# Re-splitting the expert-gather ring between the u and v streams (six slots each), with the projection staging buffers and early-gather waits adjusted to match

A Trainium2 kernel in raw Bass, reviewed for correctness before it was run.

## The reference

~~~python
import jax
import jax.numpy as jnp
from jax import lax
import numpy as np
D_MODEL = 1024
BATCH = 1
SEQ = 1024
DEPTH = 1
DEC_BATCH = 1
DEC_SEQ = 32
PAST_LEN = 512
CHUNK = 64
NORM_EPS = 1e-6
ML_HEADS = 4
ML_HEAD_DIM = 128
ML_WIDTH = ML_HEADS * ML_HEAD_DIM
SWA_HEADS = 8
SWA_KV_HEADS = 2
SWA_GROUP = SWA_HEADS // SWA_KV_HEADS
SWA_HEAD_DIM = 64
SWA_WIDTH = SWA_HEADS * SWA_HEAD_DIM
SWA_KV_WIDTH = SWA_KV_HEADS * SWA_HEAD_DIM
WINDOW = 128
WINDOW_CHUNKS = WINDOW // CHUNK
ROPE_THETA = 500000.0
ROPE_DIM = SWA_HEAD_DIM // 4
MIX_WIDTH = ML_WIDTH + SWA_WIDTH
IN_SPLITS = (ML_WIDTH, 2 * ML_WIDTH, 3 * ML_WIDTH, 4 * ML_WIDTH, 4 * ML_WIDTH + ML_HEADS, 4 * ML_WIDTH + 2 * ML_HEADS, 4 * ML_WIDTH + 2 * ML_HEADS + SWA_WIDTH, 4 * ML_WIDTH + 2 * ML_HEADS + SWA_WIDTH + SWA_KV_WIDTH)
IN_COLS = 4 * ML_WIDTH + 2 * ML_HEADS + SWA_WIDTH + 2 * SWA_KV_WIDTH
PEER_HEADS = 8
N_KEYS = 128
N_EXPERTS = N_KEYS * N_KEYS
PEER_TOPK = 16
PEER_KEY_DIM = 256
PEER_HALF = PEER_KEY_DIM // 2
PEER_BLOCK = 128
kernel_name = "hymba_mlstm_swa_peer_stream_step"
def rmsnorm(x, w):
    xf = x.astype(jnp.float32)
    y = xf * lax.rsqrt(jnp.mean(xf * xf, axis=-1, keepdims=True) + NORM_EPS)
    return (y * w.astype(jnp.float32)).astype(x.dtype)
def head_rmsnorm(h, w):
    B, T, H, Dh = h.shape
    hf = h.astype(jnp.float32)
    y = hf * lax.rsqrt(jnp.mean(hf * hf, axis=-1, keepdims=True) + NORM_EPS)
    return y.reshape(B, T, H * Dh) * w.astype(jnp.float32)
def rope(x, pos):
    half = ROPE_DIM // 2
    inv = ROPE_THETA ** (-jnp.arange(half, dtype=jnp.float32) * 2.0 / ROPE_DIM)
    ang = pos.astype(jnp.float32)[:, None] * inv[None, :]
    cos = jnp.cos(ang)[:, None, :]
    sin = jnp.sin(ang)[:, None, :]
    xf = x.astype(jnp.float32)
    x1 = xf[..., :half]
    x2 = xf[..., half:ROPE_DIM]
    out = jnp.concatenate([x1 * cos - x2 * sin, x2 * cos + x1 * sin, xf[..., ROPE_DIM:]], axis=-1)
    return out.astype(x.dtype)
def mlstm_chunk(carry, inp):
    c, n, m = carry
    q, k, v, ig, lf = inp
    L = q.shape[2]
    b = jnp.cumsum(lf, axis=-1)
    causal = jnp.tril(jnp.ones((L, L), dtype=bool))
    logd = jnp.where(causal, b[..., :, None] - b[..., None, :] + ig[..., None, :], -jnp.inf)
    m_inter = b + m[..., None]
    m_t = jnp.maximum(m_inter, jnp.max(logd, axis=-1))
    dmat = jnp.exp(logd - m_t[..., None])
    w_inter = jnp.exp(m_inter - m_t)
    qk = jnp.einsum('bhtd,bhsd->bhts', q, k) * dmat
    num = w_inter[..., None] * jnp.einsum('bhed,bhtd->bhte', c, q) + jnp.einsum('bhts,bhse->bhte', qk, v)
    den = w_inter * jnp.einsum('bhd,bhtd->bht', n, q) + jnp.sum(qk, axis=-1)
    h = num / jnp.maximum(jnp.abs(den), jnp.exp(-m_t))[..., None]
    b_last = b[..., -1]
    logw = b_last[..., None] - b + ig
    m_new = jnp.maximum(b_last + m, jnp.max(logw, axis=-1))
    w_s = jnp.exp(logw - m_new[..., None])
    decay = jnp.exp(b_last + m - m_new)
    c_new = decay[..., None, None] * c + jnp.einsum('bhs,bhse,bhsd->bhed', w_s, v, k)
    n_new = decay[..., None] * n + jnp.einsum('bhs,bhsd->bhd', w_s, k)
    return (c_new, n_new, m_new), h
def mlstm_scan(q, k, v, ig, lf, c0, n0, m0, chunk_len):
    f32 = jnp.float32
    B, T, H, Dh = q.shape
    nc = T // chunk_len
    def to_chunks(a):
        a = a.astype(f32).reshape((B, nc, chunk_len) + a.shape[2:])
        return jnp.moveaxis(jnp.moveaxis(a, 3, 2), 1, 0)
    carry0 = (c0.astype(f32), n0.astype(f32), m0.astype(f32))
    (c, n, m), h = lax.scan(mlstm_chunk, carry0, (to_chunks(q), to_chunks(k), to_chunks(v), to_chunks(ig), to_chunks(lf)))
    h = jnp.swapaxes(jnp.moveaxis(h, 0, 1), 2, 3).reshape(B, T, H, Dh)
    return h, c, n, m
def sink_softmax(s, sinks):
    sk = sinks.astype(jnp.float32).reshape(SWA_KV_HEADS, SWA_GROUP, 1, 1)
    mx = jnp.maximum(jnp.max(s, axis=-1, keepdims=True), sk)
    p = jnp.exp(s - mx)
    return p / (jnp.sum(p, axis=-1, keepdims=True) + jnp.exp(sk - mx))
def swa_prompt(q, k, v, sinks):
    B, S = q.shape[:2]
    nc = S // CHUNK
    scale = SWA_HEAD_DIM ** -0.5
    qc = q.reshape(B, nc, CHUNK, SWA_KV_HEADS, SWA_GROUP, SWA_HEAD_DIM)
    pad = ((0, 0), (WINDOW, 0), (0, 0), (0, 0))
    kp = jnp.pad(k, pad).reshape(B, nc + WINDOW_CHUNKS, CHUNK, SWA_KV_HEADS, SWA_HEAD_DIM)
    vp = jnp.pad(v, pad).reshape(B, nc + WINDOW_CHUNKS, CHUNK, SWA_KV_HEADS, SWA_HEAD_DIM)
    kw = jnp.concatenate([kp[:, j:j + nc] for j in range(WINDOW_CHUNKS + 1)], axis=2)
    vw = jnp.concatenate([vp[:, j:j + nc] for j in range(WINDOW_CHUNKS + 1)], axis=2)
    key_chunk = jnp.arange(nc)[:, None] - WINDOW_CHUNKS + (jnp.arange(WINDOW + CHUNK) // CHUNK)[None, :]
    valid = (key_chunk >= 0)[None, :, None, None, None, :]
    s = jnp.einsum('bctkgd,bcskd->bckgts', qc, kw).astype(jnp.float32) * scale
    s = jnp.where(valid, s, -jnp.inf)
    p = sink_softmax(s, sinks).astype(v.dtype)
    o = jnp.einsum('bckgts,bcskd->bctkgd', p, vw)
    return o.reshape(B, S, SWA_WIDTH)
def swa_sample(q, k_all, v_all, sinks):
    B, T = q.shape[:2]
    scale = SWA_HEAD_DIM ** -0.5
    qg = q.reshape(B, T, SWA_KV_HEADS, SWA_GROUP, SWA_HEAD_DIM)
    s = jnp.einsum('btkgd,bskd->bkgts', qg, k_all).astype(jnp.float32) * scale
    p = sink_softmax(s, sinks).astype(v_all.dtype)
    o = jnp.einsum('bkgts,bskd->btkgd', p, v_all)
    return o.reshape(B, T, SWA_WIDTH)
def peer(xblocks, w_q, sub_keys_1, sub_keys_2, expert_u, expert_v):
    def block(xb):
        TB = xb.shape[0]
        q = (xb @ w_q).reshape(TB, PEER_HEADS, PEER_KEY_DIM)
        s1 = jnp.einsum('thd,nd->thn', q[..., :PEER_HALF], sub_keys_1)
        s2 = jnp.einsum('thd,nd->thn', q[..., PEER_HALF:], sub_keys_2)
        t1, i1 = lax.top_k(s1, PEER_TOPK)
        t2, i2 = lax.top_k(s2, PEER_TOPK)
        cand = (t1[..., :, None] + t2[..., None, :]).reshape(TB, PEER_HEADS, PEER_TOPK * PEER_TOPK)
        cidx = (i1[..., :, None] * N_KEYS + i2[..., None, :]).reshape(TB, PEER_HEADS, PEER_TOPK * PEER_TOPK)
        top, sel = lax.top_k(cand, PEER_TOPK)
        idx = jnp.take_along_axis(cidx, sel, axis=-1)
        g = jax.nn.softmax(top.astype(jnp.float32), axis=-1).astype(xb.dtype)
        u = jnp.take(expert_u, idx, axis=0)
        a = jax.nn.gelu(jnp.einsum('thkd,td->thk', u, xb), approximate=False)
        ve = jnp.take(expert_v, idx, axis=0)
        return jnp.einsum('thk,thkd->td', g * a, ve)
    return lax.map(block, xblocks)
def layer(x, pos, prompt, k_cache, v_cache, c0, n0, m0,
          norm_mix_w, w_in, mlstm_if_bias, mlstm_norm_w, swa_sinks, w_out,
          norm_ffn_w, peer_w_q, peer_sub_keys_1, peer_sub_keys_2, peer_u, peer_v):
    f32 = jnp.float32
    B, T, _ = x.shape
    h = rmsnorm(x, norm_mix_w)
    proj = h @ w_in
    mq, mk, mv, mo, mi, mf, sq, sk, sv = jnp.split(proj, IN_SPLITS, axis=-1)
    mshape = (B, T, ML_HEADS, ML_HEAD_DIM)
    gate = jnp.concatenate([mi, mf], axis=-1).astype(f32) + mlstm_if_bias.astype(f32)
    ig = gate[..., :ML_HEADS]
    lf = jax.nn.log_sigmoid(gate[..., ML_HEADS:])
    if prompt:
        c0 = jnp.zeros((B, ML_HEADS, ML_HEAD_DIM, ML_HEAD_DIM), f32)
        n0 = jnp.zeros((B, ML_HEADS, ML_HEAD_DIM), f32)
        m0 = jnp.zeros((B, ML_HEADS), f32)
        chunk_len = CHUNK
    else:
        chunk_len = T
    hm, c_new, n_new, m_new = mlstm_scan(mq.reshape(mshape), mk.reshape(mshape) * (ML_HEAD_DIM ** -0.5), mv.reshape(mshape), ig, lf, c0, n0, m0, chunk_len)
    hm = jax.nn.sigmoid(mo) * head_rmsnorm(hm, mlstm_norm_w).astype(x.dtype)
    q = rope(sq.reshape(B, T, SWA_HEADS, SWA_HEAD_DIM), pos)
    k = rope(sk.reshape(B, T, SWA_KV_HEADS, SWA_HEAD_DIM), pos)
    v = sv.reshape(B, T, SWA_KV_HEADS, SWA_HEAD_DIM)
    if prompt:
        hs = swa_prompt(q, k, v, swa_sinks)
        k_win = k[:, -WINDOW:]
        v_win = v[:, -WINDOW:]
    else:
        k_all = jnp.concatenate([k_cache.astype(k.dtype), k], axis=1)
        v_all = jnp.concatenate([v_cache.astype(v.dtype), v], axis=1)
        hs = swa_sample(q, k_all, v_all, swa_sinks)
        k_win = k_all[:, -WINDOW:]
        v_win = v_all[:, -WINDOW:]
    x = x + jnp.concatenate([hm, hs], axis=-1) @ w_out
    h2 = rmsnorm(x, norm_ffn_w)
    blocks = h2.reshape(B * T // PEER_BLOCK, PEER_BLOCK, D_MODEL) if prompt else h2
    x = x + peer(blocks, peer_w_q, peer_sub_keys_1, peer_sub_keys_2, peer_u, peer_v).reshape(B, T, D_MODEL)
    return x, k_win, v_win, c_new, n_new, m_new
def setup_inputs(seed: int = 0) -> dict:
    key = jax.random.key(seed)
    ks = jax.random.split(key, 24)
    f32 = jnp.float32
    def nrm(k, shape, scale):
        return scale * jax.random.normal(k, shape, f32)
    x_prompt = nrm(ks[0], (BATCH, SEQ, D_MODEL), 1.0)
    x_sample = nrm(ks[1], (DEC_BATCH, DEC_SEQ, D_MODEL), 1.0)
    cache_swa_k = nrm(ks[2], (DEPTH, DEC_BATCH, WINDOW, SWA_KV_HEADS, SWA_HEAD_DIM), 1.0)
    cache_swa_v = nrm(ks[3], (DEPTH, DEC_BATCH, WINDOW, SWA_KV_HEADS, SWA_HEAD_DIM), 1.0)
    state_mlstm_c = nrm(ks[4], (DEPTH, DEC_BATCH, ML_HEADS, ML_HEAD_DIM, ML_HEAD_DIM), 0.05)
    state_mlstm_n = nrm(ks[5], (DEPTH, DEC_BATCH, ML_HEADS, ML_HEAD_DIM), 0.1)
    state_mlstm_m = nrm(ks[6], (DEPTH, DEC_BATCH, ML_HEADS), 1.0)
    norm_mix_w = 1.0 + nrm(ks[7], (DEPTH, D_MODEL), 0.02)
    w_in = nrm(ks[8], (DEPTH, D_MODEL, IN_COLS), D_MODEL ** -0.5)
    i_bias = nrm(ks[9], (DEPTH, ML_HEADS), 0.1)
    f_bias = 3.0 + jnp.linspace(0.0, 3.0, ML_HEADS, dtype=f32) + nrm(ks[10], (DEPTH, ML_HEADS), 0.1)
    mlstm_if_bias = jnp.concatenate([i_bias, f_bias], axis=-1)
    mlstm_norm_w = 1.0 + nrm(ks[11], (DEPTH, ML_WIDTH), 0.02)
    swa_sinks = nrm(ks[12], (DEPTH, SWA_HEADS), 0.5)
    w_out = nrm(ks[13], (DEPTH, MIX_WIDTH, D_MODEL), MIX_WIDTH ** -0.5)
    norm_ffn_w = 1.0 + nrm(ks[14], (DEPTH, D_MODEL), 0.02)
    peer_w_q = nrm(ks[15], (DEPTH, D_MODEL, PEER_HEADS * PEER_KEY_DIM), D_MODEL ** -0.5)
    peer_sub_keys_1 = nrm(ks[16], (DEPTH, N_KEYS, PEER_HALF), PEER_HALF ** -0.5)
    peer_sub_keys_2 = nrm(ks[17], (DEPTH, N_KEYS, PEER_HALF), PEER_HALF ** -0.5)
    peer_u = nrm(ks[18], (DEPTH, N_EXPERTS, D_MODEL), D_MODEL ** -0.5)
    peer_v = nrm(ks[19], (DEPTH, N_EXPERTS, D_MODEL), 0.5)
    norm_final_w = 1.0 + nrm(ks[20], (D_MODEL,), 0.02)
    return {"x_prompt": x_prompt, "x_sample": x_sample,
            "cache_swa_k": cache_swa_k, "cache_swa_v": cache_swa_v,
            "state_mlstm_c": state_mlstm_c, "state_mlstm_n": state_mlstm_n, "state_mlstm_m": state_mlstm_m,
            "norm_mix_w": norm_mix_w, "w_in": w_in, "mlstm_if_bias": mlstm_if_bias, "mlstm_norm_w": mlstm_norm_w,
            "swa_sinks": swa_sinks, "w_out": w_out, "norm_ffn_w": norm_ffn_w,
            "peer_w_q": peer_w_q, "peer_sub_keys_1": peer_sub_keys_1, "peer_sub_keys_2": peer_sub_keys_2,
            "peer_u": peer_u, "peer_v": peer_v, "norm_final_w": norm_final_w}
def reference(x_prompt, x_sample, cache_swa_k, cache_swa_v, state_mlstm_c, state_mlstm_n, state_mlstm_m,
              norm_mix_w, w_in, mlstm_if_bias, mlstm_norm_w, swa_sinks, w_out, norm_ffn_w,
              peer_w_q, peer_sub_keys_1, peer_sub_keys_2, peer_u, peer_v, norm_final_w):
    pos_p = jnp.arange(x_prompt.shape[1], dtype=jnp.int32)
    pos_s = PAST_LEN + jnp.arange(x_sample.shape[1], dtype=jnp.int32)
    xp = x_prompt
    xs = x_sample
    kp_l, vp_l, cp_l, np_l, mp_l = [], [], [], [], []
    ks_l, vs_l, cs_l, ns_l, ms_l = [], [], [], [], []
    for l in range(DEPTH):
        w = (norm_mix_w[l], w_in[l], mlstm_if_bias[l], mlstm_norm_w[l], swa_sinks[l], w_out[l],
             norm_ffn_w[l], peer_w_q[l], peer_sub_keys_1[l], peer_sub_keys_2[l], peer_u[l], peer_v[l])
        xp, kp, vp, cp, npv, mp = layer(xp, pos_p, True, None, None, None, None, None, *w)
        xs, ksn, vsn, csn, nsn, msn = layer(xs, pos_s, False, cache_swa_k[l], cache_swa_v[l],
                                            state_mlstm_c[l], state_mlstm_n[l], state_mlstm_m[l], *w)
        kp_l.append(kp); vp_l.append(vp); cp_l.append(cp); np_l.append(npv); mp_l.append(mp)
        ks_l.append(ksn); vs_l.append(vsn); cs_l.append(csn); ns_l.append(nsn); ms_l.append(msn)
    y_prompt = rmsnorm(xp, norm_final_w)
    y_sample = rmsnorm(xs, norm_final_w)
    new_swa_k_prompt = jnp.stack(kp_l, axis=0)
    new_swa_v_prompt = jnp.stack(vp_l, axis=0)
    new_mlstm_c_prompt = jnp.stack(cp_l, axis=0)
    new_mlstm_n_prompt = jnp.stack(np_l, axis=0)
    new_mlstm_m_prompt = jnp.stack(mp_l, axis=0)
    new_swa_k_sample = jnp.stack(ks_l, axis=0)
    new_swa_v_sample = jnp.stack(vs_l, axis=0)
    new_mlstm_c_sample = jnp.stack(cs_l, axis=0)
    new_mlstm_n_sample = jnp.stack(ns_l, axis=0)
    new_mlstm_m_sample = jnp.stack(ms_l, axis=0)
    return (y_prompt, y_sample,
            new_swa_k_prompt, new_swa_v_prompt, new_mlstm_c_prompt, new_mlstm_n_prompt, new_mlstm_m_prompt,
            new_swa_k_sample, new_swa_v_sample, new_mlstm_c_sample, new_mlstm_n_sample, new_mlstm_m_sample)
_drawn_inputs = setup_inputs
def setup_inputs(seed=0):
    import zlib
    import numpy as np
    out = dict(_drawn_inputs(seed))
    spreads = {}
    factors = {'swa_sinks': 8.0, 'norm_final_w': 2.951}
    for name, (base, spread) in spreads.items():
        noise = np.random.default_rng([zlib.crc32(name.encode()), seed]).standard_normal(out[name].shape)
        drawn = base * np.exp(spread * noise) if base else spread * noise
        out[name] = jnp.asarray(drawn.astype(out[name].dtype))
    for name, factor in factors.items():
        out[name] = (out[name] * factor).astype(out[name].dtype)
    return out
~~~

## The kernel before

This version passed the check below.

Parts that the change does not touch are left out, as marked.

~~~python
from contextlib import ExitStack
import concourse.bass as bass
import numpy as np
from concourse import mybir
F32 = mybir.dt.float32
U32 = mybir.dt.uint32
I32 = mybir.dt.int32
ALU = mybir.AluOpType
ACT = mybir.ActivationFunctionType
AX = mybir.AxisListType
P = 128
D = 1024
DC = D // P
SEQ = 1024
DEC = 32
PAST = 512
MH, MD = 4, 128
MW = MH * MD
QH, KVH, HD = 8, 2, 64
GRP = QH // KVH
WIN = 128
CHUNK = 64
ROT = 8
THETA = 500000.0
COLS = 4 * MW + 2 * MH + QH * HD + 2 * KVH * HD
PH, NK, TOPK = 8, 128, 16
QC = 2 * PH
EPS = 1e-6
BIG = 1e30
LOW = -3.0e38
TILES = 1 + SEQ // P
SAMPLE = TILES - 1
OFF_Q, OFF_K, OFF_O = 0, MW, 2 * MW
OFF_G = 3 * MW
OFF_SQ = OFF_G + 2 * MH
OFF_SK = OFF_SQ + QH * HD
OFF_SV = OFF_SK + KVH * HD
PJ = OFF_SV + KVH * HD
PC = [(c, min(512, COLS - c)) for c in range(0, COLS, 512)]
NC_ = len(PC)
SUB = 32
NU = 5
NV = 7
GROUPS = 2 * (SEQ // SUB + 1)
FIRST = 4
AGAIN = 288
ORDER = [0, 1, 2, 3, 5, 6, 7, SAMPLE, FIRST]
AT_S, AT_LAST = TILES - 2, TILES - 1
PE_AT = [("qk_transpose", 0, 5), ("gate_sums", 0, 11), ("spread_max", 0, 15), ("products", 0, 21), ("outer", 0, 25),
         ("attn_transpose", 0, 33), ("attn_scores", 0, 37), ("probs_transpose", 0, 46), ("attn_out", 0, 50), ("final_weights", 0, 51),
         ("cat_transpose", 0, 54)]
PE_AT += [("out_proj", i, 58 + i // 2) for i in range(8)] + [("h2_transpose", 0, 72)]
PE_AT += [("query", i, 75 + i) for i in range(16)] + [("score_keys", i, 91 + i) for i in range(4)]
ACT_AT = [("softplus", 0, 7), ("qk_copy", 0, 8), ("decay_matrix", 0, 17), ("decay_weights", 0, 19), ("state_part", 0, 23),
          ("squares", 0, 27), ("order_heads", 0, 31), ("attn_copy", 0, 35), ("softmax_exp", 0, 43), ("probs_copy", 0, 48),
          ("cat_copy", 0, 56), ("norm_root", 0, 68), ("h2_copy", 0, 74)]
ACT_AT += [("query_copy", i, 79 + 4 * i) for i in range(4)]
DVE_AT = [("gates", 0, 5), ("qk_copy", 0, 9), ("running_max", 0, 13), ("decay_args", 0, 17), ("decay_weights", 0, 19),
          ("mlstm_out", 0, 25), ("new_state", 0, 27), ("rotate", 0, 29), ("mlstm_cat", 0, 31), ("attn_copy", 0, 35),
          ("softmax_max", 0, 39), ("softmax_max", 1, 40), ("softmax_args", 0, 41), ("softmax_sum", 0, 46), ("probs_copy", 0, 48),
          ("concat", 0, 52), ("finish", 0, 53), ("cat_copy", 0, 56), ("residual", 0, 66), ("normalise", 0, 70), ("h2_copy", 0, 74)]
EARLY_END = 57
EARLY_AT = ((10, 0), (14, 2), (20, 4), (24, 6), (32, 7), (36, 9), (46, 11), (50, 14), (54, 15), (EARLY_END, 16))
UNITS = [(c, m) for c in range(3) for m in range(1, FIRST)]
BEHIND = len(UNITS)
UNITS += [(3, 1), (4, 1), (5, 1), (3, 2), (3, 3), (4, 2), (4, 3), (5, 2), (5, 3)]
UNIT_PE = {-16: 10, -14: 11, -12: 12, -10: 13, -8: 14, -6: 15, -4: 16, -2: 17}
UNIT_ACT = {-12: 10, -7: 12, 1: 14, 3: 16}
UNIT_DVE = {-11: 11, -4: 13, 1: 15, 4: 17}
UNIT_PO = [n % 6 for n in range(BEHIND)] + [4, 5, 6, 7, 8, 9, 4, 5, 6]
def rows_of(m):
    return DEC if m == SAMPLE else P
def window(m):
    return 8 * TOPK * (m - 1) - 50
def slot_of(m, r):
    if m == 1:
        return -4 + r * 85 // 100
    if m == 2:
        return 78 + r * 120 // 100
    if m == 3:
        return 206 + r * 85 // 100 if r < 51 else 263 + (r - 51) * 56 // 100
    if m == 4:
        return 390 + r * 60 // 100
    if m == SAMPLE:
        return window(m) + 16 + r * 106 // 100
    return window(m) + r * 124 // 100
def keep_at(m):
    return 8 * TOPK * m - 52
def project_at(n, c, half):
    return AGAIN + 2 * (((n - FIRST) * NC_ + c) * 2 + half) - (2 * 2 * (NC_ - 2) if n == AT_LAST else 0)
def chunks_until(n):
    return NC_ * n if n <= AT_S else NC_ * (n - 1) + 2
def copies_until(n):
    return 3 * n if n <= AT_S else 3 * (n - 1) + 1
def p_landed(m):
    return 64 * m if m < FIRST else 64 * (m - 1) + 16
def by_slot(table):
    out = {}
    for m in range(1, TILES):
        for s, i, r in table:
            out.setdefault(slot_of(m, r), []).append((s, i, m))
    return out
def by_chunk(table):
    out = {}
    for s, i, r in table:
        if r < EARLY_END:
            out.setdefault(next(h for a, h in EARLY_AT if r < a), []).append((s, i, 0))
    return out
def stored(b, n):
    return 16 * sum(x == b for x in UNIT_PO[:n])
def program(nc, x_prompt, x_sample, cache_k, cache_v, st_c, st_n, st_m, norm_mix_w, w_in, if_bias, mnorm_w, sinks,
            w_out, norm_ffn_w, w_q, keys_1, keys_2, peer_u, peer_v, norm_final_w, rot_tab,
            y, kp, vp, cp, np_, mp, ks, vs, cs, ns, ms):
    xp_d = x_prompt.rearrange("a s d -> (a s) d")
    xs_d = x_sample.rearrange("a s d -> (a s) d")
    u_d = peer_u.rearrange("a e d -> (a e) d")
    v_d = peer_v.rearrange("a e d -> (a e) d")
    proj_d = nc.dram_tensor("proj_scratch", (TILES * P, COLS), F32, kind="Internal").ap()
    def x_rows(m):
        return xs_d if m == SAMPLE else xp_d[m * P:(m + 1) * P, :]
    def row0(m):
        return 0 if m == SAMPLE else (m + 1) * P
    with ExitStack() as ctx:
        def sb(name, shape, dt=F32):
            return ctx.enter_context(nc.sbuf_tensor(name, shape, dt))
        def sem(name):
            return ctx.enter_context(nc.semaphore(name))
        weights = sb("weights", [P, DC * 2 * PH * NK + DC * D])
        win_s = [weights[:, DC * c0:DC * (c0 + w)].rearrange("p (k c) -> p k c", k=DC) for c0, w in PC]
        wout_s = weights[:, 0:DC * D].rearrange("p (k c) -> p k c", k=DC)
        wq_s = weights[:, DC * D:].rearrange("p (k c) -> p k c", k=DC)
        ring = sb("ring", [P, NU + NV, D])
        pj = sb("pj", [P, PJ])
        xt = [sb(f"xt{i}", [P, D]) for i in range(2)]
        ch = [sb(f"ch{i}", [P, D]) for i in range(2)]
        reg = sb("reg", [P, 2052])
        qkT = reg[:, 0:1024].rearrange("p (h t) -> p h t", h=8)
        junk = reg[:, 512:1024].rearrange("p (h e) -> p h e", h=MH)
        dT = reg[:, 1024:1536].rearrange("p (h t) -> p h t", h=MH)
        num = reg[:, 1536:2052].rearrange("p (h e) -> p h e", h=MH)
        rows = reg[0:MH, 1536:1920].rearrange("p (a t) -> p a t", a=3)
        rt = reg[:, 1024:1024 + 4 * (QH + KVH) * ROT].rearrange("p (i h r) -> p i h r", i=4, r=ROT)
        qr = reg[:, 0:512].rearrange("p (j g d) -> p j g d", j=GRP, g=KVH)
        qTs = reg[:, 512:1024].rearrange("p (j t) -> p j t", j=GRP)
        sm = reg[:, 0:2048].rearrange("p (h s) -> p h s", h=QH)
        t8 = reg[:, 0:1024].rearrange("p (k t) -> p k t", k=DC)
        qrow = reg[:, 1024:1536]
        pT = pj[:, 0:2048].rearrange("p (h b t) -> p h b t", h=QH, b=2)
        qT = pj[:, 0:2048].rearrange("p (c t) -> p c t", c=QC)
        vx = sb("vx", [P, MH, 129])
        ct = sb("ct", [P, MH, 129])
        mb = sb("mb", [P, MH])
        mrow = sb("mrow", [MH, 1])
        ktw = sb("ktw", [P, 2 * P])
        vprev = sb("vprev", [P, P])
        sc = sb("sc", [P, QC, NK])
        rot = sb("rot", [P, 2 * ROT])
        g8 = sb("g8", [P, 8])
        gab = sb("gab", [P, 3, MH])
        lf = sb("lf", [P, 2, MH])
        acol = sb("acol", [P, MH])
        bsum = sb("bsum", [P, 8])
        ea = sb("ea", [P, 12])
        ex = sb("ex", [P, 12])
        d4 = sb("d4", [P, 6, MH])
        s8 = sb("s8", [P, 6, QH])
        nr = sb("nr", [P, 4])
        nr1 = sb("nr1", [P, 4, 3])
        nmw = sb("nmw", [P, DC])
        t2 = sb("t2", [P, 2, TOPK])
        i2 = sb("i2", [P, 2, TOPK], U32)
        co = sb("co", [P, 2, TOPK, TOPK])
        cand = co[:, 0]
        i2f = sb("i2f", [P, 2, TOPK])
        top = sb("top", [P, 3, TOPK])
        sel = sb("sel", [P, TOPK], U32)
        ij = sb("ij", [P, 2, TOPK], U32)
        r2 = sb("r2", [P, 2, TOPK])
        idx = sb("idx", [P, 4, TOPK], U32)
        ntop = sb("ntop", [P, 3])
        ew = sb("ew", [P, TOPK])
        ez = sb("ez", [P, 2])
        dots = sb("dots", [P, 2, TOPK])
        gl = sb("gl", [P, TOPK])
        coef = sb("coef", [P, 2, TOPK])
        wk = sb("wk", [P, 2, TOPK, SUB])
        part = sb("part", [P, D])
        yr = sb("yr", [P, 3])
        ident = sb("ident", [P, P])
        triu = sb("triu", [P, P])
        rept = sb("rept", [P, SUB])
        dmask = sb("dmask", [P, P])
        ones = sb("ones", [P, 1])
        wmask = sb("wmask", [P, 2 * P])
        iota_i = sb("iota_i", [P, TOPK], I32)
        iota = sb("iota", [P, TOPK])
        bias8 = sb("bias8", [P, 8])
        sink8 = sb("sink8", [P, QH])
        mnw = sb("mnw", [P, MH])
        ffw = sb("ffw", [SUB + DC, P])
        kT = sb("kT", [P, 2, NK])
        epsc = sb("epsc", [P, 1])
        x1 = [ring[:, b, :] for b in range(2)]
        tail = DC * COLS
        hT1 = [a.rearrange("p (k t) -> p k t", k=DC) for a in (ring[:, 2, :], weights[:, tail:tail + D], ch[1][:, :], xt[1][:, :])]
        wout_first = [ring[:, 4 + 4 * b:8 + 4 * b, :].rearrange("p a d -> p (a d)").rearrange("p (k c) -> p k c", k=DC) for b in range(2)]
        wq_first = [ring[:, 4 + 2 * b:6 + 2 * b, :].rearrange("p a d -> p (a d)").rearrange("p (k c) -> p k c", k=DC) for b in range(4)]
        x1_again = reg[:, 1024:2048]
        hT1_again = [a.rearrange("p (k t) -> p k t", k=DC) for a in (reg[:, 0:1024], weights[:, tail:tail + D])]
        po_again = weights[:, tail + D:tail + D + 512]
        stash = pj[:, 0:QC * NK]
        po = [sc[:, 4 * b:4 * b + 4, :].rearrange("p c k -> p (c k)") for b in range(4)]
        po += [a[:, h * 512:h * 512 + 512] for a in (part, ring[:, NU + 5, :], ring[:, NU + 6, :]) for h in range(2)]
        first = [pj[:, 0:512], pj[:, 512:1024], vx[:, :, 0:MD], pj[:, 1024:1536], pj[:, 1536:2048], pj[:, 2048:PJ]]
        keys_in = ch[1][:, 0:2 * P]
        mn4 = ch[1][0:MH, 2 * P:3 * P]
        nm8 = ch[1][0:DC, 3 * P:4 * P]
        mx = ctx.enter_context(nc.psum_tensor("mx", [P, 4, 512], F32))
        h2p = ctx.enter_context(nc.psum_tensor("h2p", [P, D], F32))
        acc = ctx.enter_context(nc.psum_tensor("acc", [P, D], F32))
        pbank = [acc[:, c % 2 * 512:c % 2 * 512 + PC[c][1]] for c in range(NC_)]
        unit_bank = [acc[:, 0:512], acc[:, 512:1024]]
        pbank_again = [mx[:, 2 + c % 2, 0:PC[c][1]] for c in range(NC_)]
        bcol, blast = mx[:, 0, 0:4], mx[:, 0, 4:8]
        gcol, glast = mx[:, 0, 8:12], mx[:, 0, 12:16]
        brow, arow = mx[0:MH, 0, 16:144], mx[0:MH, 0, 144:272]
        const_in, pool_const, const_ready = sem("const_in"), sem("pool_const"), sem("const_ready")
        nmw_in, keys_landed, nmw_transposed, nmw_ready = sem("nmw_in"), sem("keys_landed"), sem("nmw_transposed"), sem("nmw_ready")
        win_in, x1_in, x1_again_in = [sem(f"win_in{c}") for c in range(NC_)], [sem("x1_in0"), sem("x1_in1")], sem("x1_again_in")
        rms1_ready, rinv1_ready, h1_transposed = sem("rms1_ready"), sem("rinv1_ready"), sem("h1_transposed")
        hT1_act, hT1_dve, chunk_ready = sem("hT1_act"), sem("hT1_dve"), sem("chunk_ready")
        chunk_act, chunk_dve = sem("chunk_act"), sem("chunk_dve")
        proj_out, po_out = [sem(f"proj_out{b}") for b in range(10)], sem("po_out")
        wout_in, wq_in = sem("wout_in"), sem("wq_in")
        keysT_ready, keysT_copied = sem("keysT_ready"), sem("keysT_copied")
        state_in, stateT_ready, state_set = sem("state_in"), sem("stateT_ready"), sem("state_set")
        p_in, x_in = sem("p_in"), sem("x_in")
        gates_ready, softplus_ready, lf_ready = sem("gates_ready"), sem("softplus_ready"), sem("lf_ready")
        qk_transposed, mqT_ready, mkT_ready = sem("qk_transposed"), sem("mqT_ready"), sem("mkT_ready")
        sums_ready, qk_ready, grow_ready = sem("sums_ready"), sem("qk_ready"), sem("grow_ready")
        gb_ready, dT_ready, exparg_ready, ex_ready = sem("gb_ready"), sem("dT_ready"), sem("exparg_ready"), sem("ex_ready")
        wT_ready, num_ready, inter_ready = sem("wT_ready"), sem("num_ready"), sem("inter_ready")
        den_ready, dc_ready, state_ready, mrms_ready = sem("den_ready"), sem("dc_ready"), sem("state_ready"), sem("mrms_ready")
        rope_ready, qr_ready, swa_transposed = sem("rope_ready"), sem("qr_ready"), sem("swa_transposed")
        sqT_ready, skT_ready, swa_scored = sem("sqT_ready"), sem("skT_ready"), sem("swa_scored")
        smarg_ready, probs_ready, probs_transposed = sem("smarg_ready"), sem("probs_ready"), sem("probs_transposed")
        pT_act, pT_dve, attn_ready, cat_ready = sem("pT_act"), sem("pT_dve"), sem("attn_ready"), sem("cat_ready")
        rows_transposed, t8_act, t8_dve = sem("rows_transposed"), sem("t8_act"), sem("t8_dve")
        mixed_ready, x2_ready, rms2_ready, h2_ready = sem("mixed_ready"), sem("x2_ready"), sem("rms2_ready"), sem("h2_ready")
        query_ready, qT_ready, keys_scored, sc_ready = sem("query_ready"), sem("qT_ready"), sem("keys_scored"), sem("sc_ready")
        stashed = sem("stashed")
        topk_done, h2p_set = sem("topk_done"), sem("h2p_set")
        u_in = [sem(f"u_in{i}") for i in range(NU)]
        v_in = [sem(f"v_in{i}") for i in range(NV)]
        u_free, v_free = sem("u_free"), sem("v_free")
        exp_ready, dots_done, gelu_ready, wk_ready = sem("exp_ready"), sem("dots_done"), sem("gelu_ready"), sem("wk_ready")
        part_ready, sub_ready, sub_out = sem("part_ready"), sem("sub_ready"), sem("sub_out")
        yrms_ready, y_ready, y_out = sem("yrms_ready"), sem("y_ready"), sem("y_out")
        fiw_set = sem("fiw_set")
        wout_first_in, wq_first_in = [sem(f"wout_first_in{i}") for i in range(2)], [sem(f"wq_first_in{i}") for i in range(4)]
        first_used, first_scored, first_kept = sem("first_used"), sem("first_scored"), sem("first_kept")
        outs_done, st_ready, st_copied, st_out = sem("outs_done"), sem("st_ready"), sem("st_copied"), sem("st_out")
        def copy_probs(eng, half, n):
            copy = eng.copy if half == 0 else eng.tensor_copy
            src = mx[:, 2 * half:2 * half + 2, :].rearrange("p b (h w t) -> p (b h) w t", h=2, w=2)
            dst = pT[:, 4 * half:4 * half + 4, :, :]
            copy(dst[:, :, 0, 0:n], src[:, :, 0, 0:n])
            copy(dst[0:n, :, 1, 0:n], src[0:n, :, 1, 0:n])
        block = ctx.enter_context(nc.Block())
        @block.sync
        def _(sp):
            def load_x1(m):
                if m >= 2:
                    sp.wait_ge(h1_transposed, m - 1)
                    sp.wait_ge(rms1_ready, m - 1)
                sp.dma_start(x1[m % 2][:, :], x_rows(m)).then_inc(x1_in[m % 2], 16)
            def load_x1_again(n):
                m = ORDER[n]
                if n > FIRST:
                    sp.wait_ge(h1_transposed, n)
                    sp.wait_ge(rms1_ready, n)
                for q in range(P // rows_of(m)):
                    sp.dma_start(x1_again[q * rows_of(m):(q + 1) * rows_of(m), :], x_rows(m)).then_inc(x1_again_in, 16)
            def load_p(m):
                sp.wait_ge(keys_scored, m)
                if m == SAMPLE:
                    sp.wait_ge(outs_done, 16 * 4)
                r, n = row0(m), rows_of(m)
                if m == FIRST:
                    sp.dma_start(rot[0:n, :], rot_tab[r:r + n, :]).then_inc(p_in, 16)
                    return
                sp.dma_start(pj[0:n, 0:OFF_O], proj_d[r:r + n, 0:2 * MW]).then_inc(p_in, 16)
                sp.dma_start(vx[0:n, :, 0:MD], proj_d[r:r + n, 2 * MW:3 * MW].rearrange("t (h e) -> t h e", h=MH)).then_inc(p_in, 16)
                sp.dma_start(pj[0:n, OFF_O:PJ], proj_d[r:r + n, 3 * MW:COLS]).then_inc(p_in, 16)
                sp.dma_start(rot[0:n, :], rot_tab[r:r + n, :]).then_inc(p_in, 16)
            def load_x(m):
                if m >= 2:
                    sp.wait_ge(y_out, 16 * (m - 1))
                sp.dma_start(xt[m % 2][0:rows_of(m), :], x_rows(m)).then_inc(x_in, 16)
            def store_y(m):
                sp.wait_ge(y_ready, m + 1)
                r, n = row0(m), rows_of(m)
                sp.dma_start(y[r:r + n, :], xt[m % 2][0:n, :]).then_inc(y_out, 16)
# ... lines 304 to 308 left out
            def store_unit(n):
                c, m = UNITS[n]
                sp.wait_ge(chunk_dve if n % 2 else chunk_act, 3 + n // 2 + 1)
                (c0, w), b = PC[c], UNIT_PO[n]
                sp.dma_start(proj_d[row0(m):row0(m) + P, c0:c0 + w], po[b][:, 0:w]).then_inc(proj_out[b], 16)
            def load_win(c):
                c0, w = PC[c]
# ... lines 316 to 366 left out
            for old, new in ((cache_k, ks), (cache_v, vs)):
                sp.dma_start(new[0, 0, 0:WIN - DEC], old[0, 0, DEC:WIN]).then_inc(outs_done, 16)
            load_x(0)
            load_x1(2)
            load_wout_first(0)
            load_wout_first(1)
            load_x1(3)
            for n in range(6):
                store_unit(n)
            sp.wait_ge(chunk_ready, NC_ + 6)
            load_wout()
            for n in range(6, BEHIND):
                store_unit(n)
            sp.wait_ge(chunk_ready, NC_ + 9)
            load_wq(0)
            sp.wait_ge(first_used, 1)
            load_wq_first(0)
            load_wq_first(1)
            sp.wait_ge(mixed_ready, 1)
            load_wq_first(2)
            load_wq_first(3)
            store_unit(BEHIND)
            sp.wait_ge(first_used, 2)
            load_wq_first(4)
            sp.wait_ge(query_ready, 1)
            load_wq_first(5)
            sp.wait_ge(first_used, 3)
            load_wq_first(6)
            sp.wait_ge(query_ready, 2)
            load_wq_first(7)
            for n in range(BEHIND + 1, BEHIND + 3):
                store_unit(n)
            for b in range(7):
                sp.wait_ge(proj_out[b], stored(b, BEHIND + 3))
            load_p(1)
            for n in range(BEHIND + 3, len(UNITS)):
                store_unit(n)
                if UNITS[n][1] == FIRST - 1:
                    sp.wait_ge(chunk_ready, NC_ + n + 1)
                    load_wq(2 * (UNITS[n][0] - 2))
            load_x(1)
            for b in range(10):
                sp.wait_ge(proj_out[b], stored(b, len(UNITS)))
            for m in range(2, TILES):
                if m == FIRST:
                    project_again()
                if m == SAMPLE:
                    sp.wait_ge(rope_ready, SAMPLE)
                    sp.dma_start(kp[0, 0].rearrange("s g d -> s (g d)"), pj[:, OFF_SK:OFF_SV]).then_inc(outs_done, 16)
                    sp.dma_start(vp[0, 0].rearrange("s g d -> s (g d)"), pj[:, OFF_SV:PJ]).then_inc(outs_done, 16)
                    store_state(cp, np_, mp, 1)
                    sp.wait_ge(st_out, 16 * 3)
                    sp.dma_start(ch[0][:, 0:MW].rearrange("e (h d) -> e h d", h=MH), st_c[0, 0].rearrange("h e d -> e h d")).then_inc(state_in, 16)
                    sp.dma_start(ch[0][0:MH, 512:640], st_n[0, 0]).then_inc(state_in, 16)
                    sp.dma_start(ch[0][:, 640:768], cache_k[0, 0].rearrange("s g d -> s (g d)")).then_inc(state_in, 16)
                    sp.dma_start(vprev[:, :], cache_v[0, 0].rearrange("s g d -> s (g d)")).then_inc(state_in, 16)
                    sp.dma_start(mb[:, :], st_m[0, 0].partition_broadcast(P)).then_inc(state_in, 16)
                    sp.dma_start(mrow[:, :], st_m[0, 0].rearrange("(h a) -> h a", a=1)).then_inc(state_in, 16)
                load_p(m)
                store_y(m - 2)
                load_x(m)
            sp.wait_ge(rope_ready, TILES)
            sp.dma_start(ks[0, 0, WIN - DEC:WIN].rearrange("s g d -> s (g d)"), pj[0:DEC, OFF_SK:OFF_SV]).then_inc(outs_done, 16)
            sp.dma_start(vs[0, 0, WIN - DEC:WIN].rearrange("s g d -> s (g d)"), pj[0:DEC, OFF_SV:PJ]).then_inc(outs_done, 16)
            store_state(cs, ns, ms, 2)
            store_y(TILES - 2)
            store_y(TILES - 1)
            sp.wait_ge(st_out, 16 * 6)
            sp.wait_ge(outs_done, 16 * 6)
            sp.wait_ge(y_out, 16 * TILES)
        @block.gpsimd
        def _(pool):
            for t, v in ((ident, 0.0), (triu, 1.0), (dmask, 0.0), (ones, 1.0), (wmask, 0.0), (ea, 0.0)):
                pool.memset(t[:], v)
            pool.iota(iota_i[:, :], [[1, TOPK]], base=0, channel_multiplier=0)
            pool.drain()
            pool.affine_select(out=ident[:, :], in_=ident[:, :], compare_op=ALU.not_equal, fill=1.0, base=0,
                               pattern=[[-1, P]], channel_multiplier=1)
            for t, fill in ((triu, 0.0), (dmask, BIG)):
                pool.affine_select(out=t[:, :], in_=t[:, :], compare_op=ALU.is_ge, fill=fill, base=0,
                                   pattern=[[1, P]], channel_multiplier=-1)
            pool.memset(wmask[:, 0:WIN], -BIG)
            pool.memset(wmask[0:CHUNK, WIN + CHUNK:], -BIG)
            pool.drain().then_inc(pool_const, 1)
            def gather_u(g, k):
                n = TOPK * g + k
                if k == 0:
                    pool.wait_ge(topk_done, g + 1)
                if n >= NU:
                    pool.wait_ge(u_free, n - NU + 1)
                elif n == NU - 1:
                    pool.wait_ge(query_ready, 3)
                pool.indirect_dma_start(ring[:, n % NU, :], None, u_d,
                                        bass.IndirectOffsetOnAxis(ap=idx[:, g % 4, k:k + 1], axis=0)).then_inc(u_in[n % NU], 16)
            def gather_v(g, k):
                n = TOPK * g + k
                if n >= NV:
                    pool.wait_ge(v_free, n - NV + 1)
                elif n >= NV - 2:
                    for b in (6, 7) if n == NV - 2 else (8, 9):
                        pool.wait_ge(proj_out[b], stored(b, len(UNITS)))
                pool.indirect_dma_start(ring[:, NU + n % NV, :], None, v_d,
                                        bass.IndirectOffsetOnAxis(ap=idx[:, g % 4, k:k + 1], axis=0)).then_inc(v_in[n % NV], 16)
            for k in range(TOPK):
                gather_u(0, k)
            for g in range(GROUPS):
                for k in range(TOPK):
                    if g + 1 < GROUPS:
                        gather_u(g + 1, k)
                    gather_v(g, k)
        @block.scalar
        def _(act):
            S = nc.scalar
            def rms1(m):
                a, b = m % 4 if m < FIRST else m % 2, m % 2
                if m < FIRST:
                    act.wait_ge(x1_in[b], 16 * (m // 2 + 1))
                    x, junk1 = x1[b], hT1[m]
                    if m == 2:
                        act.wait_ge(keysT_ready, 1)
                        act.wait_ge(nmw_transposed, 1)
                else:
                    act.wait_ge(x1_again_in, 16 * (m - FIRST + (1 if m < AT_S else 4)))
                    act.wait_ge(query_ready, 4 * FIRST)
                    x, junk1 = x1_again, hT1_again[b]
                if m >= FIRST:
                    act.wait_ge(chunk_ready, chunks_until(m - 1))
                S.activation(junk1.rearrange("p k t -> p (k t)"), x, ACT.Square, accum_out=nr1[:, a, 0:1])
                act.drain()
                S.activation(nr1[:, a, 1:2], nr1[:, a, 0:1], ACT.Sqrt, scale=1.0 / D, bias=epsc[:, 0:1])
                act.drain().then_inc(rms1_ready, 1)
            def hT1_copy(m):
                n = rows_of(ORDER[m])
                act.wait_ge(h1_transposed, m + 1)
                act.wait_ge(nmw_ready, 1)
                to, src = (hT1[m], h2p[:, 0:512]) if m < FIRST else (hT1_again[m % 2], mx[:, 0, :])
                for k in range(4):
                    S.activation(to[:, k, 0:n], src[:, k * P:k * P + n], ACT.Copy, scale=nmw[:, k:k + 1])
                act.drain().then_inc(hT1_act, 1)
            def chunk_copy(m, c):
                act.wait_ge(chunk_ready, chunks_until(m) + c + 1)
                act.wait_ge(rinv1_ready, m + 1)
                scale = nr1[:, m % 4 if m < FIRST else m % 2, 2:3]
                if m == AT_LAST:
                    if c == 2:
                        S.activation(first[c], pbank_again[c].rearrange("p (h e) -> p h e", h=MH), ACT.Copy, scale=scale)
                    else:
                        S.activation(first[c], pbank_again[c], ACT.Copy, scale=scale)
                elif m >= FIRST:
                    if m > FIRST or c > 0:
                        act.wait_ge(po_out, 16 * (NC_ * (m - FIRST) + c))
                    if m == AT_S:
                        S.activation(po_again[:, :], mx[:, 2, :], ACT.Copy, scale=scale)
                    else:
                        S.activation(po_again[:, 0:PC[c][1]], pbank_again[c], ACT.Copy, scale=scale)
                elif c == 2:
                    S.activation(first[c], pbank[c].rearrange("p (h e) -> p h e", h=MH), ACT.Copy, scale=scale)
                else:
                    S.activation(first[c], pbank[c], ACT.Copy, scale=scale)
                act.drain().then_inc(chunk_act, 1)
            def unit_copy(n):
                (c, m), b = UNITS[n], UNIT_PO[n]
                act.wait_ge(chunk_ready, NC_ + n + 1)
                act.wait_ge(rinv1_ready, m + 1)
                if stored(b, n) > 0:
                    act.wait_ge(proj_out[b], stored(b, n))
                S.activation(po[b][:, 0:PC[c][1]], unit_bank[n % 2][:, 0:PC[c][1]], ACT.Copy, scale=nr1[:, m, 2:3])
                act.drain().then_inc(chunk_act, 1)
            early = by_chunk(ACT_AT)
            def first_tiles():
                rms1(1)
                for c in range(NC_):
                    if c % 2:
                        hT1_copy(c // 2) if c > 1 else rms1(2)
                    else:
                        chunk_copy(0, c)
                for h in range(2 * BEHIND):
                    if h == 0:
                        rms1(3)
                    elif h == 2:
                        hT1_copy(3)
# ... lines 548 to 664 left out
            def gather_parts(q):
# ... lines 666 to 668 left out
                if q == 0:
                    for b in (4, 5):
                        act.wait_ge(proj_out[b], stored(b, len(UNITS)))
                S.copy(part[other, :], acc[other, :])
                act.drain().then_inc(part_ready, 1)
            def square_rows(q):
                m, s = q // 4, q % 4
                act.wait_ge(sub_out, q + 1)
                if s == 3 or m == SAMPLE:
                    n = rows_of(m)
                    if m > 0:
                        act.wait_ge(y_ready, m)
                    S.activation(part[0:n, :], xt[m % 2][0:n, :], ACT.Square, accum_out=yr[0:n, 0:1])
                    act.drain()
                    S.activation(yr[0:n, 1:2], yr[0:n, 0:1], ACT.Sqrt, scale=1.0 / D, bias=epsc[0:n, 0:1])
# ... lines 684 to 732 left out
        def _(dve):
            V = nc.vector
# ... lines 735 to 767 left out
            def unit_copy(n):
                (c, m), b = UNITS[n], UNIT_PO[n]
                dve.wait_ge(chunk_ready, NC_ + n + 1)
                if stored(b, n) > 0:
                    dve.wait_ge(proj_out[b], stored(b, n))
                V.tensor_scalar(po[b][:, 0:PC[c][1]], unit_bank[n % 2][:, 0:PC[c][1]], nr1[:, m, 2:3], None, ALU.mult)
                dve.drain().then_inc(chunk_dve, 1)
            def chunk_copy_sample():
# ... lines 776 to 786 left out
            def first_tiles():
                norm1(1)
                for c in range(NC_):
                    if c % 2:
                        chunk_copy(0, c)
                        hT1_copy(c // 2) if c > 1 else norm1(2)
                for h in range(2 * BEHIND):
                    if h == 0:
                        norm1(3)
# ... lines 796 to 1050 left out
            for s, i, r in DVE_AT:
                if r >= EARLY_END:
                    mix(s, i, 0)
                    if s == "normalise":
                        unit_copy(BEHIND)
            for stage in range(11):
                topk(0, stage)
            steps = by_slot(DVE_AT)
            for g in range(-1, GROUPS - 1):
                for k in range(TOPK):
                    t, n = TOPK * g + k, TOPK * (g + 1) + k
                    if k == 0 and g % 2:
                        dve.wait_ge(h2p_set, (g + 1) // 2 + 1)
                    dve.wait_ge(u_in[n % NU], 16 * (n // NU + 1))
                    V.scalar_tensor_tensor(ring[:, n % NU, :], ring[:, n % NU, :], 1.0, h2p[:, :], ALU.mult, ALU.mult,
                                           accum_out=dots[:, (g + 1) % 2, k:k + 1]).then_inc(u_free, 1)
                    if k == TOPK - 1:
# ... lines 1068 to 1106 left out
        def _(pe):
            T = nc.tensor
# ... lines 1109 to 1166 left out
            def first_tiles():
                for c in range(NC_):
                    if c in (3, 5):
                        transpose1(c // 2)
                    project(c)
                for h in range(2 * BEHIND):
                    if h == 2:
                        transpose1(3)
# ... lines 1175 to 1374 left out
            def gather_parts(q):
# ... lines 1376 to 1379 left out
                for half in range(2):
                    cols = slice(half * 512, half * 512 + 512)
                    last = T.matmul(acc[r, cols], ident[other, other], part[other, cols], start=False, stop=True)
                last.then_inc(sub_ready, 1)
            def begin_parts(q):
# ... lines 1385 to 1394 left out
            for s, i, r in PE_AT:
                if r >= EARLY_END:
                    mix(s, i, 0)
                    if s == "out_proj" and i == 7:
                        project_unit(BEHIND)
                    if s == "query" and i == 7:
                        score_first()
# ... lines 1402 to 1404 left out
            for g in range(-1, GROUPS):
                for k in range(TOPK):
# ... lines 1407 to 1413 left out
                    if g >= 0 and k % 2:
# ... lines 1415 to 1418 left out
                        for n in (t - 1, t):
                            pe.wait_ge(v_in[n % NV], 16 * (n // NV + 1))
                        for half in range(2):
                            cols = slice(half * 512, half * 512 + 512)
                            for i in (k - 1, k):
                                own = i % 2 == 0
                                j = (g // 2 + (0 if own else 2)) % 4 * SUB
                                last = T.matmul(acc[j:j + SUB, cols], wk[:, g % 2, i, :], ring[:, NU + (TOPK * g + i) % NV, cols],
                                                start=g % 2 == 0 and i < 2, stop=not own and g % 2 == 1 and i == TOPK - 1)
                                if half:
# ... lines 1429 to 1450 left out
_INS = ["x_prompt", "x_sample", "cache_swa_k", "cache_swa_v", "state_mlstm_c", "state_mlstm_n", "state_mlstm_m",
        "norm_mix_w", "w_in", "mlstm_if_bias", "mlstm_norm_w", "swa_sinks", "w_out", "norm_ffn_w", "peer_w_q",
        "peer_sub_keys_1", "peer_sub_keys_2", "peer_u", "peer_v", "norm_final_w"]
_OUTS = [(TILES * P, D), (1, 1, WIN, KVH, HD), (1, 1, WIN, KVH, HD), (1, 1, MH, MD, MD), (1, 1, MH, MD), (1, 1, MH),
# ... lines 1455 to 1462 left out
def kernel(**inputs):
# ... lines 1464 to 1467 left out
    for name in _INS + ["rotation"]:
        a = rotation_table() if name == "rotation" else np.ascontiguousarray(inputs[name])
        arrays[f"in_{name}_dram"] = a
        args.append(nc.dram_tensor(f"in_{name}_dram", a.shape, mybir.dt.from_np(a.dtype), kind="ExternalInput").ap())
    for i, shape in enumerate(_OUTS):
        args.append(nc.dram_tensor(f"out_{i}_dram", shape, F32, kind="ExternalOutput").ap())
# ... lines 1474 to 1479 left out
~~~

## The change

The twelve ring slots that receive gathered expert rows are divided 6/6 between `peer_u` and `peer_v` instead of 5/7, so the u gathers feeding the dot products run one row further ahead of VectorE. The two ring slots borrowed as projection staging stay at physical slots 10 and 11. The last deferred projection unit moves to the `part` buffer, so the early v gathers no longer wait for it. The wait that protects the first tile's query weights is widened to cover the second u slot they overlap.

~~~diff
--- before.py
+++ after.py
@@ -38,10 +38,10 @@
 PJ = OFF_SV + KVH * HD
 PC = [(c, min(512, COLS - c)) for c in range(0, COLS, 512)]
 NC_ = len(PC)
 SUB = 32
-NU = 5
-NV = 7
+NU = 6
+NV = 6
 GROUPS = 2 * (SEQ // SUB + 1)
 FIRST = 4
 AGAIN = 288
 ORDER = [0, 1, 2, 3, 5, 6, 7, SAMPLE, FIRST]
@@ -66,9 +66,9 @@
 UNITS += [(3, 1), (4, 1), (5, 1), (3, 2), (3, 3), (4, 2), (4, 3), (5, 2), (5, 3)]
 UNIT_PE = {-16: 10, -14: 11, -12: 12, -10: 13, -8: 14, -6: 15, -4: 16, -2: 17}
 UNIT_ACT = {-12: 10, -7: 12, 1: 14, 3: 16}
 UNIT_DVE = {-11: 11, -4: 13, 1: 15, 4: 17}
-UNIT_PO = [n % 6 for n in range(BEHIND)] + [4, 5, 6, 7, 8, 9, 4, 5, 6]
+UNIT_PO = [n % 6 for n in range(BEHIND)] + [4, 5, 6, 7, 8, 9, 4, 5, 4]
 def rows_of(m):
     return DEC if m == SAMPLE else P
 def window(m):
     return 8 * TOPK * (m - 1) - 50
@@ -209,9 +209,9 @@
         hT1_again = [a.rearrange("p (k t) -> p k t", k=DC) for a in (reg[:, 0:1024], weights[:, tail:tail + D])]
         po_again = weights[:, tail + D:tail + D + 512]
         stash = pj[:, 0:QC * NK]
         po = [sc[:, 4 * b:4 * b + 4, :].rearrange("p c k -> p (c k)") for b in range(4)]
-        po += [a[:, h * 512:h * 512 + 512] for a in (part, ring[:, NU + 5, :], ring[:, NU + 6, :]) for h in range(2)]
+        po += [a[:, h * 512:h * 512 + 512] for a in (part, ring[:, NU + 4, :], ring[:, NU + 5, :]) for h in range(2)]
         first = [pj[:, 0:512], pj[:, 512:1024], vx[:, :, 0:MD], pj[:, 1024:1536], pj[:, 1536:2048], pj[:, 2048:PJ]]
         keys_in = ch[1][:, 0:2 * P]
         mn4 = ch[1][0:MH, 2 * P:3 * P]
         nm8 = ch[1][0:DC, 3 * P:4 * P]
@@ -453,9 +453,9 @@
                 if k == 0:
                     pool.wait_ge(topk_done, g + 1)
                 if n >= NU:
                     pool.wait_ge(u_free, n - NU + 1)
-                elif n == NU - 1:
+                elif n >= NU - 2:
                     pool.wait_ge(query_ready, 3)
                 pool.indirect_dma_start(ring[:, n % NU, :], None, u_d,
                                         bass.IndirectOffsetOnAxis(ap=idx[:, g % 4, k:k + 1], axis=0)).then_inc(u_in[n % NU], 16)
             def gather_v(g, k):
~~~

## The check

The check is the build for the chip, then a run in the instruction-level simulator with its race detector on. The run must end, and the outputs must be finite and agree with the reference within bounds. The ways it can end:

A. it passes
B. a data race: two accesses to the same memory (SBUF, PSUM or DRAM) that nothing orders, a PSUM bank conflict among them
C. a semaphore race: a wait that different increments can meet, or an increment or clear that is not ordered with a wait and can change what the wait sees
D. deadlock or hang: instructions wait on each other for ever, whether the build finds the cycle, the simulator stops, or the run times out
E. NaN or inf turns up in an output or on the way
F. wrong values: finite, but they differ from the reference by more than the check allows
G. a read of memory that was never written or still holds another tile's data, or an access out of bounds
H. the build refuses the kernel: no space, an operand or instruction that the hardware rules do not allow, or a check of the builder such as low-precision accumulation
I. the chip stops the program with an error

## The review, before the run

**Ring map.** The ring still has 12 slots. u now owns 0..5 and v owns 6..11. Early tenants have fixed addresses: `x1` in 0 and 1, `hT1[0]` in 2, `wout_first` in 4..11, and `wq_first[b]` in `4+2b` and `5+2b`. The staging list now names `ring[:, NU + 4, :]` and `ring[:, NU + 5, :]`, which are slots 10 and 11 as before.

**First u gathers.** n=4 and n=5 land in slots 4 and 5, both `wq_first[0]`. That buffer's last content is query load 4.
- Sixteen queries take two per load, and `query_ready` counts every four. `query_ready` 3 therefore follows queries 8..11, which use loads 4 and 5.
- `elif n >= NU - 2` gives both gathers that wait. A leftover `n == NU - 1` would have left slot 4 exposed.
- From n=6 on, `u_free >= n - NU + 1` guards reuse.

**First v gathers.** n=0..3 land in slots 6..9 with no explicit wait.
- The pool reaches them only after `gather_u(1, 0)`, which needs `u_free >= 11`.
- VectorE raises `u_free` that far only after `sc_ready` 1, which follows all sixteen queries of the first tile. The old version relied on the same chain through `u_free`.
- n=4 (slot 10) waits for po 6 and 7, and n=5 (slot 11) for po 8 and 9. This matches `NV - 2`.

**The moved unit.** `BEHIND` is 9, so there are 18 units. Unit 17 now uses po 4, the first half of `part`.
- po 4 is used by units 4, 9, 15 and 17. `unit_copy(17)` waits for `stored(4, 17)` = 48, so unit 15's store has finished before the overwrite.
- `gather_parts(0)` waits for `proj_out[4]` at `stored(4, len(UNITS))` = 64 before writing `part`.
- po 6 now totals 16, from unit 11 alone, and `gather_v` uses the same function.
- Before `load_p(1)`, `stored(b, BEHIND + 3)` covers units 0..11, whose po numbers are unchanged.
- Each po 4 store follows the full completion of the previous one, so no wait can be met by mixed increments.

**New wait edge.** VectorE at slot 4 now waits for store 15, hence for stores 12..14 on SP and for ScalarE's unit 14 at its slot 1.
- VectorE's `qk_copy` of tile 1 at slot 3 already needs PE's transpose at slot 0. That follows PE units 16 and 17, which reuse the accumulator halves of units 14 and 15.
- So slot 3 already depended on those copies. The edge adds only SP stores that need nothing from VectorE beyond slot 1.

**Steady-state counts.** `u_in`, `v_in`, the VectorE operand and the PE operand all use `n % NU` or `n % NV`. Each slot is regathered only after its consumer waited for 16 more, and the Trainium skill's DMA page says only the full 16 means the data landed. `idx[:, g % 4]` reuse is tightened by a smaller `NV`, not loosened.

**Least trusted: deadlock from the shorter v ring.** VectorE at slot t needs `gather_u` number t+16. The pool issues it after v gather t-1, which waits for PE to free v row t-7; previously row t-8. PE cannot free the first row of a group before VectorE has built that group's `wk`.
- If `wk` is built after the dot product at k=7, the kernel hangs now and did not before. Up to k=6 it works.
- The placement is in omitted lines. It needs 16 dots finished and one gelu, so an early slot is likely.
- Unit 17 at slot 4, whose `acc` half PE needs for its first v product, is inside the bound.
- Other PE waits in the tables follow VectorE work of equal or lower `r`, so the lost slot does not matter there. A larger `NU` only relaxes the opposite direction.

**Safe.** Ring size and the number of ring semaphores are unchanged. Operand shapes, dtypes, PSUM use and arithmetic order are untouched. No new byte is read before it is written.

Chances: A 86%, B 4%, C 1%, D 6%, E 0.5%, F 1%, G 1%, H 0.4%, I 0.1%.

Forecast: A

## The result

The version passed the check. It also gave the right result on a Trainium2 chip.

## An earlier try

An earlier version of this change failed with a data race:

~~~text
RaceCondition: Single-core race (core 0)
WRITE(ring) without proper synchronization with prior op READ(ring) which is PE instruction #365, but this WRITE is only synchronized with PE instructions through #364. The current op is SDMA packets on SWDGE queue 0 (qPoolDynamic) engines 0,1,2,3,4,5,6,7,8,9,10,11,12,13,14,15 (#4 on engine 0).
Prior Instruction I-17920 :  PE Matmult wait:S[wq_first_in0]>=32 out=[dt.float32@mx_set+1024:[[2048, 128], [1, 128]]] in=[dt.float32@reg_set:[[2052, 128], [1, 128]], dt.float32@ring_set+4096:[[12288, 128], [1, 128]]] start_tensor_calc=True stop_tensor_calc=False tile_size=(128, 128) tile_position=(0, 0) 
Current Instruction I-366 :  PL DMACopy out=[dt.float32@ring_set+4096:[[12288, 128], [1, 1024]]] in=[dt.float32@in_peer_u_dram_set:[[1024, 16384], [1, 1024]], dt.uint32@idx_set+4:[[64, 128], [1, 1]], R[Pool_last_index_364]] queue=qPoolDynamic mode=Copy oob_is_err=True cce_op=AluOpType.bypass single_packet=False ant_dge_precooked=False  update:S[u_in4]+=16
~~~

From that version to this one:

~~~diff
--- before.py
+++ after.py
@@ -448,19 +448,19 @@
             pool.memset(wmask[:, 0:WIN], -BIG)
             pool.memset(wmask[0:CHUNK, WIN + CHUNK:], -BIG)
             pool.drain().then_inc(pool_const, 1)
             def gather_u(g, k):
                 n = TOPK * g + k
                 if k == 0:
                     pool.wait_ge(topk_done, g + 1)
                 if n >= NU:
                     pool.wait_ge(u_free, n - NU + 1)
-                elif n == NU - 1:
+                elif n >= NU - 2:
                     pool.wait_ge(query_ready, 3)
                 pool.indirect_dma_start(ring[:, n % NU, :], None, u_d,
                                         bass.IndirectOffsetOnAxis(ap=idx[:, g % 4, k:k + 1], axis=0)).then_inc(u_in[n % NU], 16)
             def gather_v(g, k):
                 n = TOPK * g + k
                 if n >= NV:
                     pool.wait_ge(v_free, n - NV + 1)
                 elif n >= NV - 2:
                     for b in (6, 7) if n == NV - 2 else (8, 9):
~~~

## Which parts matter

Each of these was run through the same check:

- the change without its part at lines 42 to 43 (from `NU = 5`) of the kernel before: failed with a data race ("RaceCondition: Single-core race (core 0) / WRITE(ring) without proper synchronization with prior op READ(ring) that updates proj_out7 to 16, but this WRITE only waited on proj_out7 >= 0. Both are SDMA packets (numbered per (queue, engine) ring, over the whole run, in the order their producers registered them): prior is packets on HWDGE queue of SP (qSPDynamicHW) engines 0,1,2,3,4,5,6,7,8,9,10,11,12,13,14,15 (#50 on engine 0); current is packets on SWDGE queue 0 (qPoolDynamic) engines 0,1,2,3,4,5,6,7,8,9,10,11,12,13,14,15 (#25 on engine 0): different DMA ")
- the change without its part at lines 70 to 70 (from `UNIT_PO = [n % 6 for n in range(BEHIND)] + [4, 5, 6, 7, 8, 9, 4, 5, 6]`) of the kernel before: passed the check
- the change without its part at lines 213 to 213 (from `po += [a[:, h * 512:h * 512 + 512] for a in (part, ring[:, NU + 5, :],`) of the kernel before: was refused by the build ("IndexError: index 12 for dimension 1 is out of range [0, 12) for [128, 12, 1024]. Note bass does not support negative indexing. /   line 1474, in kernel: program(nc, *args) /   line 213, in program: po += [a[:, h * 512:h * 512 + 512] for a in (part, ring[:, NU + 5, :], ring[:, NU + 6, :]) for h in range(2)]")

## Why

The change moves the border inside a twelve-slot ring, and several early tenants of that ring have fixed addresses. It holds because each explicit wait that protects a tenant now sits on the gathers that overwrite it.

**Slots 4 and 5 against the first tile's query weights.** `wq_first[0]` is `ring[:, 4:6, :]`, viewed as eight contraction chunks of 256 columns, or two 128-column queries per load. Its second filling is load 4, for queries 8 and 9.
- With `NU = 6`, u gathers n=4 and n=5 land in these slots and have no `u_free` wait, because n < NU.
- `elif n >= NU - 2` gives both of them `pool.wait_ge(query_ready, 3)`. The counts fit: load 5 replaces load 1 after `query_ready` 1, and load 7 replaces load 3 after 2, so each step covers four queries and 3 covers queries 8 to 11.
- The earlier try kept `n == NU - 1`, so n=4 went unguarded. The race names a gather with `idx_set+4` and `S[u_in4]` writing `ring_set+4096`, which is slot 4. The prior read is a matmul that waited for `S[wq_first_in0]>=32`, the second filling. The `elif` line is the only difference from the version that passes.

**Slots 10 and 11 against the projection stores.** `po` 6 to 9 now use `ring[:, NU + 4, :]` and `ring[:, NU + 5, :]`, which are the same physical slots as before. With `NV = 6`, v gathers n=4 and n=5 reach them, and `elif n >= NV - 2` makes these wait for `po` 6, 7 and 8, 9.
- Without the new `NU` and `NV`, the staging lies in slots 9 and 10, while v slots are 5 to 11. Gather n=4 hits slot 9, but the guard starts at n=5.
- That run raced with the store that `updates proj_out7 to 16`, which is unit 12. The writer is `#25` on the pool queue. The other report counts u gather n=4 as `#4`, so numbering starts at zero. Sixteen u gathers, then pairs of u and v, put v n=4 at 16 + 2·4 + 1 = 25.
- Without the edited `po` line, `NU + 6` is 12 and the build refuses the index.

**The moved unit.** `po` 4 now serves units 4, 9, 15 and 17. `unit_copy(17)` waits for `stored(4, 17)` = 48, and `gather_parts(0)` waits for 64 before `part` is written. Leaving this part out also passed, so correctness does not need it. Then `po` 6 serves units 11 and 17, and `gather_v` waits for both through `stored(b, len(UNITS))`.

**The shorter v ring.** A v gather n waits for `v_free` at n − 5, where it was n − 6. A dot product on VectorE at slot 7 of group 0 needs a u gather that follows v n=6, which needs v row 0 freed. PE frees that row only after `wk` is built, so building `wk` after the dot at k=7 would close a cycle. The run ended, so no such cycle exists.

**Not settled.** How many slots of margin remain before such a hang is not shown, because the `wk` placement is left out. The order that protects slots 6 to 9 rests on left-out lines and on the race detector's pass. No time was given for either split, nor for the moved unit.

## On a chip

The version also gave the right result on a Trainium2 chip, so nothing is open for that run. One right result does not by itself prove the ordering: an unordered gather may happen to land late enough. That ordering rests on the waits in the code and the race detector, together with the Trainium skill's page "DMA: Bandwidth & Descriptors", by which only the full count of 16 means that a transfer's data has landed.

## The review in hindsight

The forecast was right. The step that decided it is the map of fixed tenants against the new slot owners, and within it: "n=4 and n=5 land in slots 4 and 5, both `wq_first[0]`", followed by "A leftover `n == NU - 1` would have left slot 4 exposed." The earlier try failed in exactly that place.

The line that the staging list "now names `ring[:, NU + 4, :]` and `ring[:, NU + 5, :]`, which are slots 10 and 11 as before", with the match to `NV - 2`, covers the two other failing runs. The one `proj_out` semaphore named in a report, `proj_out7` updated to 16, agrees with `UNIT_PO`; the totals that the review gave for po 4 and po 6 appear in no report.

The place it trusted least, a hang through the shorter v ring, did not occur. The bound it gave, `wk` built after the dot at k=6 at the latest, is sound for the chain it traced, and the lines that would have closed it are left out above. It checked the moved unit and found it safe. The run with that part left out shows that this part was optional.

## What to carry to other kernels

When a shared ring is divided anew, list every tenant that sits at a fixed address and recompute which early gather now lands on it. A guard written for "the last slot" may have to become a guard for "the last two slots" if the border moves by one over such a tenant, as here. Buffers addressed relative to the border have to be recomputed together with the guards that count from the other end. Here a guard left at one slot, and separately a border out of step with the staging address, each gave a data race.
